# A change to a kernel

A Trainium2 kernel in raw Bass. Each change is traced through the code before it is run; then its result is given, and at the end why.

## The inputs

From the reference program:

~~~python
D_MODEL = 1024
BATCH = 1
SEQ = 256
DEPTH = 2
CTX_LEN = 256
GRID_W = 64
HEAD_DIM = 64
D_MIX = D_MODEL
SSD_WIDTH = 3 * D_MIX // 8
SSD_HEADS = SSD_WIDTH // HEAD_DIM
SSD_GROUPS = 2
SSD_STATE = 64
SSD_CHUNK = 128
HYENA_WIDTH = D_MIX // 4
HYENA_ORDER = 2
HYENA_BANDS = 16
HYENA_POS_DIM = 1 + 2 * HYENA_BANDS
HYENA_FILTER_HIDDEN = 64
MLSTM_WIDTH = D_MIX - SSD_WIDTH - HYENA_WIDTH
MLSTM_HEADS = MLSTM_WIDTH // HEAD_DIM
MLSTM_CHUNK = 128
SHORT_CONV = 3
N_GROUPS = 4
EXPERTS_PER_GROUP = 8
N_EXPERTS = N_GROUPS * EXPERTS_PER_GROUP
TOP_K_IN_GROUP = 2
EXPERT_HIDDEN = 256
N_MOD = 6
EPS = 1e-6
SSD_CONV_CH = SSD_WIDTH + 2 * SSD_GROUPS * SSD_STATE
IN_SIZES = (SSD_WIDTH, SSD_CONV_CH, 2 * SSD_HEADS, (HYENA_ORDER + 1) * HYENA_WIDTH,
            2 * MLSTM_WIDTH, MLSTM_WIDTH, MLSTM_WIDTH, 4 * MLSTM_HEADS)
IN_COLS = sum(IN_SIZES)
kernel_name = 'hybrid_ssd_hyena_mlstm_hmoe_dit'
~~~

The reference program's inputs, by name, type and shape:

~~~text
x: float32 [1, 256, 1024]
c: float32 [1, 1024]
ctx: float32 [1, 256, 1024]
c_ctx: float32 [1024]
w_mod: float32 [2, 1024, 6144]
b_mod: float32 [2, 6144]
norm1_w: float32 [2, 1024]
norm2_w: float32 [2, 1024]
w_in: float32 [2, 1024, 3364]
w_out: float32 [2, 1024, 1024]
ssd_conv_w: float32 [2, 3, 640]
ssd_conv_b: float32 [2, 640]
ssd_dt_bias: float32 [2, 2, 6]
ssd_a_log: float32 [2, 2, 6]
ssd_d: float32 [2, 6]
ssd_norm_w: float32 [2, 384]
hy_conv_w: float32 [2, 3, 768]
hy_conv_b: float32 [2, 768]
hy_pos_w1: float32 [2, 33, 64]
hy_pos_b1: float32 [2, 64]
hy_pos_w2: float32 [2, 64, 64]
hy_pos_b2: float32 [2, 64]
hy_pos_w3: float32 [2, 64, 1024]
hy_freq: float32 [2, 64]
hy_decay: float32 [2, 2, 2, 256]
hy_skip: float32 [2, 2, 256]
ml_conv_w: float32 [2, 3, 768]
ml_conv_b: float32 [2, 768]
ml_gate_b: float32 [2, 2, 2, 6]
ml_norm_w: float32 [2, 384]
grp_router_w: float32 [2, 1024, 4]
grp_router_b: float32 [2, 4]
exp_router_w: float32 [2, 1024, 32]
exp_router_b: float32 [2, 32]
moe_w_gate: float32 [2, 4, 8, 1024, 256]
moe_w_up: float32 [2, 4, 8, 1024, 256]
moe_w_down: float32 [2, 4, 8, 256, 1024]
final_norm_w: float32 [1024]
~~~

## The kernel

This version passes the check below. Parts that the changes do not touch are left out, as marked.

~~~python
from contextlib import ExitStack
import concourse.bass as bass
from concourse import mybir
import numpy as np
F32 = mybir.dt.float32
U32 = mybir.dt.uint32
I32 = mybir.dt.int32
BF16 = mybir.dt.bfloat16
ALU = mybir.AluOpType
ACT = mybir.ActivationFunctionType
AX = mybir.AxisListType
P = 128
D = 1024
KB = D // P
L = 256
DEPTH = 2
NT = 4
# ... lines 18 to 21 left out
MIXW = HEADS * HD
# ... lines 23 to 26 left out
N_GROUPS, PER_GROUP = 4, 8
EXPERTS = N_GROUPS * PER_GROUP
# ... lines 29 to 36 left out
NEG = -1.0e30
# ... lines 38 to 45 left out
MORE_ITEMS = 8
assert MORE_ITEMS >= (MOST_PAIRS - EXPERTS) // P
ITEMS = EXPERTS + MORE_ITEMS
AHEAD = 3
FILTER_AFTER = [("qk", 0), ("qk", 2), ("qk", 4), ("xbc", 0), ("xbc", 2)]
NOWHERE = 4096.0
# ... lines 52 to 61 left out
MOD_FIRST = range(2 * D // 256)
# ... lines 63 to 65 left out
class Tally:
# ... lines 67 to 76 left out
    def due(self, name, turns_back=0):
        assert self.first or name in self.at, name
        sem, value = self.at.get(name, ("dve_done", 1000))
        if self.turn is not None and ("in", self.turn[0], name) in self.at:
            tag, i = self.turn
            per = self.at.get(("per", tag, sem), 1)
            return self.sems[sem], i * per + (value - turns_back * per)
        return self.sems[sem], value
# ... lines 85 to 91 left out
def build(nc, A, out, at, first):
    tally = Tally(at, first)
    tick, due = tally.tick, tally.due
    with ExitStack() as ctx:
# ... lines 96 to 100 left out
        pe_done, act_done, dve_done = sem("pe_done"), sem("act_done"), sem("dve_done")
        consts_in, x_in, norm_in, out_written = sem("consts_in"), sem("x_in"), sem("norm_in"), sem("out_written")
        params_in = [sem(f"params{l}_in") for l in range(DEPTH)]
        slot_in = [sem(f"slot{s}_in") for s in range(EXPERT_SLOTS)]
        route_in = [sem(f"route{l}_in") for l in range(DEPTH)]
# ... lines 106 to 109 left out
        more_pe = [sem(f"more_pe{l}") for l in range(DEPTH)]
        more_act = [sem(f"more_act{l}") for l in range(DEPTH)]
        more_dve = [sem(f"more_dve{l}") for l in range(DEPTH)]
        more_rows_in = [sem(f"more_rows{l}_in") for l in range(DEPTH)]
        more_rows_out = [sem(f"more_rows{l}_out") for l in range(DEPTH)]
        more_weights = [sem(f"more_weights{l}_in") for l in range(DEPTH)]
# ... lines 116 to 120 left out
        ones = sb("ones", P)
# ... lines 122 to 149 left out
        grow = sb("grow", 2 * D)
        small = sb("small", 64)
# ... lines 152 to 155 left out
        ztok, otok = zotok[:, 0:NT * MIXW], zotok[:, NT * MIXW:]
# ... lines 157 to 159 left out
        xtok = sb("xtok", NT * 512)
        ktok = sb("ktok", NT * MIXW)
        ysum = sb("ysum", NT * MIXW)
        hsum = sb("hsum", NT * MIXW)
# ... lines 164 to 182 left out
        bmod_v = bmod[:, :].rearrange("p (l m k) -> p l m k", l=DEPTH, m=6)
# ... lines 184 to 190 left out
        modc_v = modc[:, :].rearrange("p (l m k s) -> p l m k s", l=DEPTH, m=6, s=2)
        ab_v = ab[:, :].rearrange("p (n k s) -> p n k s", n=4, s=2)
        grow_v = grow[:, :].rearrange("p (s d) -> p s d", s=2)
# ... lines 194 to 197 left out
        o_v = otok[:, :].rearrange("p (t c) -> p t c", t=NT)
        va_v = vaug[:, :].rearrange("p (t h c) -> p t h c", t=NT, h=HEADS)
        xtok_v = xtok[:, :].rearrange("p (t c) -> p t c", t=NT)
        ktok_v = ktok[:, :].rearrange("p (t c) -> p t c", t=NT)
        ys_v = ysum[:, :].rearrange("p (t c) -> p t c", t=NT)
        hs_v = hsum[:, :].rearrange("p (t c) -> p t c", t=NT)
# ... lines 204 to 214 left out
        hid_a, hid_b, hid_c = (hsum[:, 256 * r:256 * r + 256] for r in range(3))
        sc_v = wv[:, :].rearrange("p (u j n) -> p u j n", u=2, j=4)
        xdt, xde, ve, nds = wx[:, 0:384], wx[:, 384:768], wx[:, 768:1158], big[:, 3072:3462]
        rlm_v = grow[:, 0:2 * 2 * 384].rearrange("p (u j i n) -> p u j i n", u=2, j=2, i=3)
        ve_v = ve.rearrange("p (h c) -> p h c", h=HEADS)
        nds_v = nds.rearrange("p (h c) -> p h c", h=HEADS)
        zt_v = ysum[:, 0:1024].rearrange("p (t n) -> p t n", t=2)
        yf_v = wv[:, 0:2048].rearrange("p (b n) -> p b n", b=4)
# ... lines 223 to 228 stand in the diff
        item_hot = xtok[:, 2 * NT * P:2 * NT * (P + 3 * ITEMS)].rearrange("p (n v i) -> p n v i", n=2 * NT, v=3)
        weight_of = ztok[:, 0:44]
        token_of, pair_of = ztok[:, 64:64 + 44].bitcast(U32), ztok[:, 128:128 + 44].bitcast(U32)
        more_expert, more_flag = ztok[:, 192:192 + MORE_ITEMS].bitcast(I32), ztok[:, 208:209].bitcast(I32)
        rows_v = xn_v
        rowsT_v = qkT[:, 0:2 * D].rearrange("p (u k n) -> p u k n", u=2, k=KB)
# ... lines 235 to 237 left out
        res_v = hyT[:, 0:2 * D].rearrange("p (u n) -> p u n", u=2)
# ... lines 239 to 247 left out
        def _(sp):
# ... lines 249 to 258 left out
            def fetch(group, dst, src):
                with nc.allow_non_contiguous_dma(reason="small parameters"):
                    sp.dma_start(dst, src).then_inc(tally.sems[group], tick(group, (group,), by=16))
            def parameters(l):
# ... lines 263 to 295 left out
                for c, name in enumerate(("hy_pos_b1", "hy_pos_b2", "hy_freq")):
                    fetch(g, hcol[0:FH, c:c + 1], A[name][l].unsqueeze(1))
# ... lines 298 to 301 left out
            for name, t in (("ident", ident), ("mask", big[:, 0:2 * P]), ("sel", sel), ("keep", keep),
# ... lines 303 to 306 left out
            for l in range(DEPTH):
# ... lines 308 to 310 left out
            def modulation(l, n):
                wm = A["w_mod"][l].rearrange("(p k) n -> p k n", k=KB)
                weight(("mod", l, n), wm[:, :, 256 * n:256 * n + 256], KB)
            for l in range(DEPTH):
# ... lines 315 to 317 left out
                if l == 0:
                    for n in MOD_FIRST:
                        modulation(0, n)
# ... lines 321 to 325 left out
                        weight((name, l, q), win[:, :, c0 + 256 * q:c0 + 256 * q + w], KB)
                for n in range(MOD_FIRST.stop, MOD_SLOTS):
                    modulation(l, n)
# ... lines 329 to 341 stand in the diff
                body = 3 * PER_BODY
                def expert_src(j, e):
                    w = (wgt, wup, wdn)[j % 3]
# ... lines 345 to 378 left out
                if l + 1 < DEPTH:
# ... lines 380 to 403 left out
        def _(pe):
            def product(name):
                n = len(products)
                products.append(name)
                at[("bank", name)] = n % BANKS
                if n >= BANKS:
                    pe.wait_ge(*due(("read", products[n - BANKS])))
                return banks[n % BANKS]
            def made(name, *also):
                return tick("pe_done", ("made", name), *also)
            def mm(o, a, b, s=True, e=True, **k):
                return nc.tensor.matmul(o, a, b, start=s, stop=e, **k)
# ... lines 416 to 421 left out
            def modulation(l, n):
                m, q = n // 4, n % 4
                b = product(("mod", l, n))
                pe.wait_ge(*due(("load", ("mod", l, n))))
                w = slot(("mod", l, n), KB)
                for k in range(KB):
                    last = mm(b[0:2, 0:256], cond_v[:, k, :], w[:, k, :], k == 0, k == KB - 1)
                last.then_inc(pe_done, made(("mod", l, n), ("used", ("mod", l, n))))
                if q % 2:
                    b = product(("modc", l, m, q // 2))
                    pe.wait_ge(*due(("modrow", l, n)))
                    for k in range(KB):
                        last = nc.tensor.transpose(b[0:64, 2 * k:2 * k + 2], modrow(l, n)[0:2, k::KB], ident[0:2, 0:2])
                    last.then_inc(pe_done, made(("modc", l, m, q // 2)))
            def next_mods(part):
                if l + 1 < DEPTH:
                    for n in MOD_FIRST[2 * part:2 * part + 2]:
                        modulation(l + 1, n)
            for l in range(DEPTH):
# ... lines 441 to 465 left out
                def filter_step(n):
                    if n == 0:
                        b = product(("hid1", l))
                        mm(b[0:FH, 0:L], w1[0:POS, :], feats[0:POS, :]).then_inc(pe_done, made(("hid1", l)))
                    elif n == 1:
                        b = product(("hid2", l))
                        pe.wait_ge(*due(("sin", l, 0)))
                        mm(b[0:FH, 0:L], w2[0:FH, :], hid_c[0:FH, :]).then_inc(pe_done, made(("hid2", l)))
                    elif n == 2:
                        for t in range(2):
                            for e in range(2):
                                b = product(("taps", l, t, e))
                                pe.wait_ge(*due(("sin", l, 1)))
                                mm(b[:, :], hid_c[0:FH, t * P:(t + 1) * P], w3[0:FH, 512 * e:512 * e + 512]).then_inc(pe_done, made(("taps", l, t, e)))
# ... lines 480 to 534 left out
                for c in range(NT):
# ... lines 536 to 540 left out
                    last.then_inc(pe_done, made(("xtok", l, c)))
# ... lines 542 to 555 left out
                mm(b[:, :], ones[:, :], MX).then_inc(pe_done, made(("dcb", l)))
                stage_end(l, "inproj")
                units = [(i, d, i if d == 0 else BACK[i]) for i in range(NT) for d in range(2)]
                def weights_of(u):
# ... lines 560 to 571 left out
                    for g in range(2):
                        b = product(("cb", l, u, g))
                        mm(b[:, 0:P], xbc_v[64 * g:64 * g + 64, 3, ck], xbc_v[64 * g:64 * g + 64, 4, ck]).then_inc(pe_done, made(("cb", l, u, g)))
# ... lines 575 to 580 left out
                def outputs_of(u):
                    i, d, c = units[u]
                    ck = slice(c * P, (c + 1) * P)
                    if c >= t0:
# ... lines 585 to 596 left out
                        if i > 0:
                            b = product(("yi", l, u))
                            pe.wait_ge(*due(("state", l, u - 2)))
                            mm(b[:, 0:384], xbc_v[:, 4, ck], sst_v[:, d, :]).then_inc(pe_done, made(("yi", l, u)))
# ... lines 601 to 626 left out
                for t in range(t0, NT):
# ... lines 628 to 633 left out
                    b = product(("ymt", l, t))
# ... lines 635 to 640 left out
                streams = range(0 if l == 0 else 1, 2)
                for o in range(2):
                    for s in streams:
                        b = product(("hz", l, o, s))
# ... lines 645 to 650 left out
                    for n, mat in enumerate((dftc_v[:, :, 0:P], dftn_v[:, 1, :, :], dftc_v[:, :, P:L],
                                             dfts_v[:, :, P:L])):
                        b = product(("zf", l, o, n))
                        pe.wait_ge(*due(("zt", l, o)))
                        for t in range(2):
                            last = mm(b[:, n0:512], mat[:, t, :], zt_v[:, t, n0:512], t == 0, t == 1)
                        last.then_inc(pe_done, made(("zf", l, o, n)))
                    for n in MOD_HYENA[o]:
                        modulation(l, n)
                    for c in range(2):
                        b = product(("yt", l, o, c))
                        pe.wait_ge(*due(("yf", l, o)))
                        for s in streams:
                            for q in range(4):
                                inv = invc_v if q < 2 else invs_v
                                last = mm(b[:, s * L:(s + 1) * L], yf_v[:, q, s * L + c * P:s * L + (c + 1) * P],
                                          inv[:, q % 2, :], q == 0, q == 3)
                        last.then_inc(pe_done, made(("yt", l, o, c)))
                stage_end(l, "hyena")
                for s in streams:
# ... lines 671 to 677 stand in the diff
                    for half in range(2):
                        b = product(("out", l, t, half))
                        for q in range(2):
                            w = slot(("wout", l, 2 * half + q), KB)
                            for k in range(KB):
                                last = mm(b[:, 256 * q:256 * q + 256], yT_v[:, k, t * P:(t + 1) * P], w[:, k, :],
                                          k == 0, k == KB - 1)
                        used = [("used", ("wout", l, q)) for q in range(4)] if (t, half) == (NT - 1, 1) else []
                        last.then_inc(pe_done, made(("out", l, t, half), *used))
                stage_end(l, "outproj")
                next_mods(0)
                for k in range(KB):
                    for s in streams:
                        b = product(("h2", l, k, s))
# ... lines 692 to 695 left out
                b = product(("router", l))
                pe.wait_ge(*due(("h2T", l, "act")))
                pe.wait_ge(*due(("h2T", l, "dve")))
                for t in range(t0, NT):
                    for k in range(KB):
                        last = mm(b[:, t * 36:t * 36 + 36], hT_v[:, k, t * P:(t + 1) * P], rw_v[:, k, :],
                                  k == 0, k == KB - 1)
                last.then_inc(pe_done, made(("router", l)))
                for t in range(t0, NT):
                    for half in range(2):
                        b = product(("h2 rows", l, t, half))
                        for k in range(4):
# ... lines 708 to 714 stand in the diff
                for t in range(t0, NT):
                    for before in range(t0, t):
                        mm(b[:, 32 * t:32 * t + 32], ones[:, :], chosen_v[:, before, :], before == t0, False)
                    mm(b[:, 32 * t:32 * t + 32], tri, chosen_v[:, t, :], t == t0, True)
# ... lines 719 to 737 stand in the diff
                before = dict(tally.count)
                with pe.Fori(0, BODIES) as i:
                    tally.turn = (tag, i)
                    for n, (what, j, *half) in enumerate(TURN):
# ... lines 742 to 749 left out
                        if what == "gathered":
                            if half[0] == 0:
                                pe.wait_ge(*due(("rows", l, j)))
                            for k in range(4):
                                c0 = (4 * half[0] + k) * P
# ... lines 755 to 767 stand in the diff
                            pe.wait_ge(*due(("hid", l, j)))
                            for f in range(2):
                                last = nc.tensor.transpose(b[:, f * P:(f + 1) * P], hid_v[:, j % 2, f * P:(f + 1) * P],
                                                           ident[:, :])
                        else:
                            key = ("expert", l, 3 * j + 2)
                            if half[0] == 0:
# ... lines 775 to 779 left out
                            for f in range(2):
                                last = mm(b[:, :], hidT_v[:, j % 2, f * P:(f + 1) * P],
                                          w[:, f, 512 * half[0]:512 * half[0] + 512], f == 0, f == 1)
# ... lines 783 to 791 left out
                with pe.If(pe.value_load(more_flag[0:1, :], min_val=0, max_val=MORE_ITEMS) != 0):
                    pe.nop().then_inc(more_pe[l], 1)
                    with pe.Fori(0, MORE_ITEMS) as i:
# ... lines 795 to 801 left out
                        for y in range(2):
                            for k in range(KB):
                                last = mm(banks[2][:, EH * y:EH * y + EH], rowsT_v[:, 0, k, :], slot_v(y, KB)[:, k, :],
# ... lines 805 to 820 left out
            def step(ins, *names):
                ins.then_inc(done, tick(sem_name, ("own", who), *names))
                eng.wait_ge(*due(("own", who)))
            def bank(name):
                return banks[at[("bank", name)]]
# ... lines 826 to 832 left out
        def _(pool):
# ... lines 834 to 841 left out
            for l in range(DEPTH):
# ... lines 843 to 849 left out
                pool.wait_ge(*due(("item tables", l)))
                tag = ("moe", l)
                for j in range(4):
                    take(j, token_of[:, j:j + 1]).then_inc(pool_done, tick("pool_done", ("indices", l)))
# ... lines 854 to 859 left out
                with pool.Fori(0, BODIES) as i:
                    tally.turn = (tag, i)
                    for j in range(PER_BODY):
                        if j:
                            pool.wait_ge(*due(("made", ("turn", l, TURN.index(("gathered", j - 1, 1))))))
                            pool.wait_ge(*due(("gather index", l, j - 1)))
                        else:
                            pool.wait_ge(*due(("made", ("turn", l, TURN.index(("gathered", PER_BODY - 1, 1)))), 1))
                            pool.wait_ge(*due(("gather index", l, PER_BODY - 1), 1))
                        u = (j + AHEAD) % 4
                        take(4 + j, pair_of[:, bass.ds(i * PER_BODY + j, 1)]).then_inc(
# ... lines 871 to 876 left out
                        take(j, token_of[:, bass.ds(i * PER_BODY + j + 4, 1)]).then_inc(
# ... lines 878 to 900 left out
        def _(act):
            step, bank, stage_end = consumer("act", act, "act_done")
            def fn(o, i, f, *names, **k):
                step(nc.scalar.activation(o, i, f, **k), *names)
# ... lines 905 to 913 left out
            def next_rows(part):
                if l + 1 < DEPTH:
                    for n in MOD_FIRST[2 * part:2 * part + 2]:
                        mod_rows(l + 1, n)
            for l in range(DEPTH):
# ... lines 919 to 981 left out
                for c in range(NT):
                    act.wait_ge(*due(("made", ("xtok", l, c))))
# ... lines 984 to 1042 left out
                streams = range(0 if l == 0 else 1, 2)
                for o in range(2):
                    for s in streams:
# ... lines 1046 to 1053 left out
                for s in streams:
                    for q in range(2):
                        act.wait_ge(*due(("made", ("grow", l, 0, s, q))))
                        b = bank(("grow", l, 0, s, q))
                        fn(grow_v[:, s, :].rearrange("p (j k) -> p k j", k=KB)[:, 4 * q:4 * q + 4, :], b[:, :].rearrange(
                            "p (k j) -> p k j", k=4), ACT.Copy, ("read", ("grow", l, 0, s, q)), ("grow in", l, 0, s))
                stage_end(l, "outproj")
                square_sums(2, x_v)
                next_rows(0)
# ... lines 1063 to 1067 left out
                           scale=ab_v[:, 2, k, 1:2], bias=ab_v[:, 3, k, 1:2])
                step(nc.scalar.activation(small[:, 40:41], small[:, 4:5], ACT.Copy), ("h2T", l, "act"))
                for t in range(t0, NT):
                    for half in range(2):
# ... lines 1072 to 1099 stand in the diff
                                act.wait_ge(*due(("made", ("turn", l, TURN.index(("gate up", j - 2))))))
                            else:
                                act.wait_ge(*due(("made", ("turn", l, TURN.index(("gate up", j + 2)))), 1))
                            act.wait_ge(*due(("made", name)))
                            fn(rowsT_v[:, j % 2, 4:8, :], bank(name)[:, :].rearrange("p (k n) -> p k n", k=4), ACT.Copy,
                               ("read", name), ("rowsT", l, j, 1))
                        elif what == "gate up":
# ... lines 1107 to 1111 left out
                            fn(sg_v[:, j % 2, :], bank(name)[:, 0:EH], ACT.Silu, ("sg", l, j))
                        else:
# ... lines 1114 to 1118 left out
                            fn(res_v[:, j % 2, 512:1024], bank(name)[:, :], ACT.Copy, ("read", name),
                               ("result", l, j, "act"), scale=weight_of[:, bass.ds(i * PER_BODY + j, 1)])
                tally.looped(tag, before, BODIES)
                stage_end(l, "moe")
                with act.If(act.value_load(more_flag[0:1, :], min_val=0, max_val=MORE_ITEMS) != 0):
                    with act.Fori(0, MORE_ITEMS) as i:
                        act.wait_ge(more_pe[l], i * MORE_PRODUCTS + 3)
                        nc.scalar.activation(sg_v[:, 0, :], banks[2][:, 0:EH], ACT.Silu).then_inc(more_act[l], 1)
            t0 = 2
            for t in range(2, NT):
                act.wait_ge(*due(("x updated", DEPTH - 1, t)))
                fn(hsum[:, 0:D], x_v[:, t, :], ACT.Square, ("ss", "f", t), accum_out=small[:, t:t + 1])
            act.wait_ge(*due(("rinv", "f")))
            fn(small[:, 4:8], small[:, 4:8], ACT.Sqrt, ("rstd", "f"), ("fnw free",))
        @block.vector
        def _(dve):
            step, bank, stage_end = consumer("dve", dve, "dve_done")
            V = nc.vector
            def ts(o, a, s1, s2, op0, op1, *names):
                step(V.tensor_scalar(o, a, s1, s2, op0, op1) if op1 is not None else
                     V.tensor_scalar(o, a, s1, None, op0), *names)
            def tt(o, a, b, op, *names):
                step(V.tensor_tensor(o, a, b, op), *names)
            def stt(o, a, s, b, op0, op1, *names):
                step(V.scalar_tensor_tensor(o, a, s, b, op0, op1), *names)
            def copy(o, a, *names):
                step(V.tensor_copy(o, a), *names)
# ... lines 1146 to 1170 left out
            def next_columns(part):
                if l + 1 < DEPTH:
                    mod_columns(l + 1, 2 * part + 1)
            for l in range(DEPTH):
                t0 = 0 if l == 0 else 2
                n0 = t0 * P
                streams = range(0 if l == 0 else 1, 2)
# ... lines 1178 to 1379 left out
                def combine(u):
                    i, d, c = units[u]
                    if c >= t0:
# ... lines 1383 to 1408 left out
                        den = small[:, 54:60]
# ... lines 1410 to 1493 left out
                step(V.memset(small[:, 60:61], 0.0), ("hy z", l, 0))
                n = 512 - n0
                ns = len(streams)
                for o in range(2):
                    hc = hf_v[:, 0, o * L:(o + 1) * L]
                    def filt(k):
                        return hf_v[:, k, o * L:(o + 1) * L].unsqueeze(1).broadcast_to([P, ns, L])
# ... lines 1501 to 1517 left out
                    for c in range(2):
# ... lines 1519 to 1521 left out
                        ts(ht1[:, n0:512], b[:, n0:512], small[:, 44 + 2 * o + c:45 + 2 * o + c], None, MUL, None,
                           ("read", ("yt", l, o, c)))
                        stt(ht1[:, n0:512], z, pcol[:, 74 + 2 * o + c:75 + 2 * o + c], ht1[:, n0:512], MUL, ADD)
# ... lines 1525 to 1527 left out
                            dst = dst.rearrange("p (r w) -> p w r", r=ROWS)
                            a, g_ = (q.rearrange("p (w r) -> p w r", r=ROWS) for q in (a, g_))
                        tt(dst, a, g_, MUL, ("hy z", l, o + 1))
# ... lines 1531 to 1540 stand in the diff
                for t in range(t0, NT):
                    for half in range(2):
                        cs_ = slice(512 * half, 512 * half + 512)
                        dve.wait_ge(*due(("made", ("out", l, t, half))))
                        b = bank(("out", l, t, half))
                        dve.wait_ge(*due(("grow in", l, 0, t // 2)))
                        tt(ysum[:, 0:512], b[:, :], grow_v[:, t // 2, cs_], MUL, ("read", ("out", l, t, half)))
# ... lines 1548 to 1550 left out
                norm(2, t0)
                next_columns(0)
                for k in range(KB):
                    dve.wait_ge(*due(("made", ("h2", l, k, 1))))
# ... lines 1555 to 1560 stand in the diff
                tt(R[:, t0:, :], b[:, t0 * 36:144].rearrange("p (t n) -> p t n", n=36),
                   rb[:, :].unsqueeze(1).broadcast_to([P, NT - t0, 36]), ADD, ("read", ("router", l)))
                if t0:
                    step(V.memset(ysum[:, 0:72], 0.0))
                scr = ysum[:, 256:1024]
                def pick(vals, n, mx, mask, w):
                    step(V.tensor_reduce(mx, vals, AX.X, MAX))
                    im = iom[:, 0:n].unsqueeze(1).broadcast_to([P, NT, n])
                    tt(mask, vals, mx.unsqueeze(2).broadcast_to([P, NT, n]), ALU.is_equal)
                    tt(mask, mask, im, MUL)
                    step(V.tensor_reduce(w, mask, AX.X, MIN))
                    tt(mask, im, w.unsqueeze(2).broadcast_to([P, NT, n]), ALU.is_equal)
                def area(a, n):
                    return scr[:, a:a + NT * n].rearrange("p (t n) -> p t n", t=NT)
                gmax, gsum, tmp4 = small[:, 54:58], small[:, 60:64], ysum[:, 1024:1028]
                gmask = area(0, 4)
                pick(R[:, :, 0:4], 4, gmax, gmask, tmp4)
                ge = otok[:, 0:16].rearrange("p (t n) -> p t n", t=NT)
                tt(ge, R[:, :, 0:4], gmax.unsqueeze(2).broadcast_to([P, NT, 4]), SUB, ("r1", l))
# ... lines 1580 to 1602 stand in the diff
                step(V.reciprocal(den, den))
                tt(m2, den, otok[:, 16:20], MUL)
                nt = NT - t0
                taken = [0]
                def room(n):
                    taken[0] += n
                    return ktok[:, taken[0] - n:taken[0]]
                def tiles(n):
                    return room(nt * n).rearrange("p (t n) -> p t n", t=nt)
                rank, blk, item, tmp = tiles(32), tiles(32), tiles(32), tiles(32)
                count, more, upto, first_of = room(32), room(32), room(32), room(32)
                slot_of, item_of = room(8), room(8)
# ... lines 1615 to 1617 left out
                copy(rank, b[:, 32 * t0:P].rearrange("p (t n) -> p t n", n=32))
                copy(count, b[:, P:P + 32], ("read", ("rank", l)))
                ts(more, count, float(P), None, ALU.is_gt, None)
                stt(more, count, 2.0 * P, more, ALU.is_gt, ADD)
                stt(more, count, 3.0 * P, more, ALU.is_gt, ADD)
                step(V.tensor_tensor_scan(upto, ones[:, 0:32], more, 0.0, MUL, ADD))
                tt(first_of, upto, more, SUB)
                step(V.tensor_tensor(tmp[:, 0, :], first_of, items[:, 0:32], SUB))
                ts(tmp[:, 0, :], tmp[:, 0, :], EXPERTS - 1.0, None, ADD, None)
                ts(blk, rank, float(P), None, ALU.is_ge, None)
                stt(blk, rank, 2.0 * P, blk, ALU.is_ge, ADD)
                stt(blk, rank, 3.0 * P, blk, ALU.is_ge, ADD)
                stt(rank, blk, -1.0 * P, rank, MUL, ADD)
                tt(item, blk, tmp[:, 0:1, :].broadcast_to([P, nt, 32]), ADD)
# ... lines 1632 to 1647 stand in the diff
                def over(a):
                    return a.unsqueeze(1).broadcast_to([P, MORE_ITEMS, 32])
                tt(each, numbers, over(first_of), ALU.is_ge)
                tt(also, numbers, over(upto), ALU.is_lt)
                tt(each, each, also, MUL)
                tt(each, each, over(items[:, 0:32]), MUL)
                step(V.tensor_reduce(slot_of, each, AX.X, ADD))
# ... lines 1655 to 1672 stand in the diff
                with dve.Fori(0, BODIES) as i:
# ... lines 1674 to 1680 stand in the diff
                                dve.wait_ge(*due(("made", ("turn", l, TURN.index(("gate up", j - 2))))))
# ... lines 1682 to 1689 stand in the diff
                            else:
                                dve.wait_ge(*due(("made", ("turn", l, TURN.index(("hidden", j + 2)))), 1))
                            dve.wait_ge(*due(("made", name)))
                            dve.wait_ge(*due(("sg", l, j)))
                            tt(hid_v[:, j % 2, :], sg_v[:, j % 2, :], bank(name)[:, EH:2 * EH], MUL,
                               ("read", name), ("hid", l, j))
                        elif what == "hidden":
# ... lines 1697 to 1701 left out
                            copy(hidT_v[:, j % 2, :], bank(name)[:, 0:EH], ("read", name), ("hidT", l, j))
                        else:
# ... lines 1704 to 1708 left out
                            ts(res_v[:, j % 2, 0:512], bank(name)[:, :], weight_of[:, bass.ds(i * PER_BODY + j, 1)],
# ... lines 1710 to 1712 left out
                with dve.If(dve.value_load(more_flag[0:1, :], min_val=0, max_val=MORE_ITEMS) != 0):
                    with dve.Fori(0, MORE_ITEMS) as i:
                        dve.wait_ge(more_pe[l], i * MORE_PRODUCTS + 2)
                        V.tensor_copy(rowsT_v[:, 0, 0:4, :], banks[0][:, :].rearrange("p (k n) -> p k n", k=4)).then_inc(more_dve[l], 1)
                        V.tensor_copy(rowsT_v[:, 0, 4:8, :], banks[1][:, :].rearrange("p (k n) -> p k n", k=4)).then_inc(more_dve[l], 1)
# ... lines 1718 to 1722 left out
                        for half in range(2):
                            V.tensor_scalar(res_v[:, 0, 512 * half:512 * half + 512], banks[4 + half][:, :],
                                            weight_of[:, bass.ds(i + EXPERTS, 1)], None, MUL).then_inc(more_dve[l], 1)
                    dve.wait_ge(more_dve[l], MORE_ITEMS * MORE_DVE)
            residual(DEPTH - 1)
# ... lines 1728 to 1734 left out
def constants():
# ... lines 1736 to 1738 left out
    mask = np.stack([np.where(s_gt_l, NEG, 0.0), np.where(s_gt_l.T, NEG, 0.0)], 1)
# ... lines 1740 to 1767 left out
    c = dict(ident=np.eye(P), mask=mask, sel=sel, keep=keep, dftc=tp(cos), dfts=tp(sin), dftn=dftn,
             invc=tp(ic), invs=tp(is_), feats=feats, tcol=tcol,
             tri=p[:, None] < p[None, :], iota=np.tile(p, (P, 1)), items=np.tile(np.arange(ITEMS), (P, 1)),
             pair_no=p[:, None] + 1 + P * np.arange(2 * NT)[None, :], iom=np.tile(np.arange(EXPERTS) - 99.0, (P, 1)))
# ... lines 1772 to 1792 left out
~~~

## The check

Each version is built for the chip and then run in the instruction-level simulator with its race detector on. The run must end, and the outputs must be finite and agree with the reference within bounds. A version can fail by a data race, a semaphore race, a deadlock, NaN or inf, wrong values, a read of memory that it has not written, or a refusal by the build. The simulator fills memory that was never written with NaN and refuses most reads of bytes that still belong to an earlier tile.

## Change 1, to the kernel above

~~~diff
--- before.py
+++ after.py
@@ -223,6 +223,7 @@
         ht1, ht2 = hsum[:, 0:512], hsum[:, 512:1024]
         chosen_v = ysum[:, 1088:1088 + NT * EXPERTS].rearrange("p (t e) -> p t e", t=NT)
         decays = hfilt[:, 1024:1024 + 4 * HYW]
+        diag_v = (hsum[:, 0:D], xtok[:, 0:D])
         tri, iota = hfilt[:, 0:P], hfilt[:, P:2 * P]
         items, pair_no = hfilt[:, 2 * P:2 * P + ITEMS], hfilt[:, 2 * P + ITEMS:2 * P + ITEMS + 2 * NT]
         slot_hot = xtok[:, 0:2 * NT * P].rearrange("p (n s) -> p n s", n=2 * NT)
@@ -329,13 +330,13 @@
                 wo = A["w_out"][l].rearrange("(k p) n -> p k n", p=P)
                 for q in range(4):
                     weight(("wout", l, q), wo[:, :, 256 * q:256 * q + 256], KB)
-                if l + 1 < DEPTH:
-                    for n in MOD_FIRST:
-                        modulation(l + 1, n)
                 for who in ("pe", "act", "dve"):
                     sp.wait_ge(*due(("end", who, l, "hyena")))
                 for name, dst in (("tri", tri), ("iota", iota), ("items", items), ("pair_no", pair_no)):
                     fetch(f"route{l}_in", dst, A["const_" + name])
+                if l + 1 < DEPTH:
+                    for n in MOD_FIRST:
+                        modulation(l + 1, n)
                 wgt = A["moe_w_gate"][l].rearrange("g e (p k) f -> (g e) p k f", k=KB)
                 wup = A["moe_w_up"][l].rearrange("g e (p k) f -> (g e) p k f", k=KB)
                 wdn = A["moe_w_down"][l].rearrange("g e (f p) d -> (g e) p f d", p=P)
@@ -671,7 +672,7 @@
                     for q in range(2):
                         b = product(("grow", l, 0, s, q))
                         pe.wait_ge(*due(("gdiag", l, 0, s)))
-                        mm(b[:, :], ones[:, :], hsum[:, 512 * q:512 * q + 512]).then_inc(pe_done, made(("grow", l, 0, s, q)))
+                        mm(b[:, :], ones[:, :], diag_v[s][:, 512 * q:512 * q + 512]).then_inc(pe_done, made(("grow", l, 0, s, q)))
                 for q in range(4):
                     pe.wait_ge(*due(("load", ("wout", l, q))))
                 for t in range(t0, NT):
@@ -708,7 +709,11 @@
                             last = nc.tensor.transpose(b[:, k * P:(k + 1) * P], hT_v[:, 4 * half + k, t * P:(t + 1) * P],
                                                        ident[:, :])
                         last.then_inc(pe_done, made(("h2 rows", l, t, half)))
-                next_mods(1)
+                for s in streams:
+                    for q in range(2):
+                        b = product(("grow", l, 1, s, q))
+                        pe.wait_ge(*due(("gdiag", l, 1, s)))
+                        mm(b[:, :], ones[:, :], diag_v[s][:, 512 * q:512 * q + 512]).then_inc(pe_done, made(("grow", l, 1, s, q)))
                 b = product(("rank", l))
                 pe.wait_ge(*due((f"route{l}_in",)))
                 pe.wait_ge(*due(("chosen", l)))
@@ -719,19 +724,15 @@
                 for t in range(t0, NT):
                     last = mm(b[:, P:P + 32], ones[:, :], chosen_v[:, t, :], t == t0, t == NT - 1)
                 last.then_inc(pe_done, made(("rank", l)))
+                next_mods(1)
                 next_mods(2)
                 b = product(("tables", l))
                 combos = [y * NT + t for y in range(2) for t in range(t0, NT)]
                 for n in combos:
-                    pe.wait_ge(*due(("one-hot", l, n)))
+                    pe.wait_ge(*due(("one-hot", l, n // NT)))
                     last = mm(b[:, 0:3 * ITEMS], slot_hot[:, n, :], item_hot[:, n, :, :], n == combos[0], n == combos[-1])
                 last.then_inc(pe_done, made(("tables", l)))
                 next_mods(3)
-                for s in streams:
-                    for q in range(2):
-                        b = product(("grow", l, 1, s, q))
-                        pe.wait_ge(*due(("gdiag", l, 1, s)))
-                        mm(b[:, :], ones[:, :], hsum[:, 512 * q:512 * q + 512]).then_inc(pe_done, made(("grow", l, 1, s, q)))
                 stage_end(l, "router")
                 base = len(products)
                 tag = ("moe", l)
@@ -755,13 +756,14 @@
                                 last = nc.tensor.transpose(b[:, k * P:(k + 1) * P], rows_v[:, j, c0:c0 + P], ident[:, :])
                         elif what == "gate up":
                             pe.wait_ge(*due(("rowsT", l, j, 0)))
-                            pe.wait_ge(*due(("rowsT", l, j, 1)))
                             for y in range(2):
                                 key = ("expert", l, 3 * j + y)
                                 used.append(("used", key))
                                 pe.wait_ge(*due(("load", key)))
                                 w = slot(key, KB)
                                 for k in range(KB):
+                                    if (y, k) == (0, 4):
+                                        pe.wait_ge(*due(("rowsT", l, j, 1)))
                                     last = mm(b[:, EH * y:EH * y + EH], rowsT_v[:, j % 2, k, :], w[:, k, :],
                                               k == 0, k == KB - 1)
                         elif what == "hidden":
@@ -1072,28 +1074,27 @@
                         act.wait_ge(*due(("made", ("h2 rows", l, t, half))))
                         fn(xn_v[:, t, 512 * half:512 * half + 512], bank(("h2 rows", l, t, half))[:, :], ACT.Copy,
                            ("read", ("h2 rows", l, t, half)), ("h2 staged", l, t))
-                next_rows(1)
-                act.wait_ge(*due(("r1", l)))
-                fn(otok[:, 0:16], otok[:, 0:16], ACT.Exp, ("r2", l))
-                act.wait_ge(*due(("r3", l)))
-                fn(otok[:, 16:20], otok[:, 16:20], ACT.Exp, ("r4", l))
-                next_rows(2)
-                next_rows(3)
                 for s in streams:
                     for q in range(2):
                         act.wait_ge(*due(("made", ("grow", l, 1, s, q))))
                         b = bank(("grow", l, 1, s, q))
                         fn(grow_v[:, s, :].rearrange("p (j k) -> p k j", k=KB)[:, 4 * q:4 * q + 4, :], b[:, :].rearrange(
                             "p (k j) -> p k j", k=4), ACT.Copy, ("read", ("grow", l, 1, s, q)), ("grow in", l, 1, s))
+                act.wait_ge(*due(("r1", l)))
+                fn(otok[:, 0:16], otok[:, 0:16], ACT.Exp, ("r2", l))
+                act.wait_ge(*due(("r3", l)))
+                fn(otok[:, 16:20], otok[:, 16:20], ACT.Exp, ("r4", l))
+                next_rows(1)
+                next_rows(2)
+                next_rows(3)
                 stage_end(l, "router")
                 tag = ("moe", l)
                 before = dict(tally.count)
                 with act.Fori(0, BODIES) as i:
                     tally.turn = (tag, i)
-                    fn(small[:, 41:42], small[:, 40:41], ACT.Silu)
                     for n, (what, j, *half) in enumerate(TURN):
                         name = ("turn", l, n)
-                        if what == "hidden" or half == [0]:
+                        if what == "hidden" or half == [0] or (what, j) == ("gathered", 0):
                             continue
                         if what == "gathered":
                             if j >= 2:
@@ -1531,10 +1532,7 @@
                 stage_end(l, "hyena")
                 def gate_diagonals(n):
                     for s in streams:
-                        if s != streams[0]:
-                            for q in range(2):
-                                dve.wait_ge(*due(("made", ("grow", l, n, s - 1, q))))
-                        tt(hsum[:, 0:1024].rearrange("p (k j) -> p k j", k=KB),
+                        tt(diag_v[s].rearrange("p (k j) -> p k j", k=KB),
                            ident[:, :].unsqueeze(1).broadcast_to([P, KB, P]),
                            modc_v[:, l, 3 * n + 2, :, 1 - s:2 - s].broadcast_to([P, KB, P]), MUL, ("gdiag", l, n, s))
                 gate_diagonals(0)
@@ -1555,6 +1553,7 @@
                     b = bank(("h2", l, k, 1))
                     ts(hT_v[:, k, L:2 * L], b[:, 0:L], ab_v[:, 2, k, 0:1], ab_v[:, 3, k, 0:1], MUL, ADD,
                        ("read", ("h2", l, k, 1)), ("h2T", l, "dve"))
+                gate_diagonals(1)
                 R = ysum[:, 0:144].rearrange("p (t n) -> p t n", t=NT)
                 dve.wait_ge(*due(("made", ("router", l))))
                 b = bank(("router", l))
@@ -1580,23 +1579,19 @@
                 E = area(16, 32)
                 pen = area(144, 4)
                 ts(pen, gmask, -NEG, NEG, MUL, ADD)
-                for t in range(NT):
-                    e4 = E[:, t, :].rearrange("p (g e) -> p g e", g=N_GROUPS)
-                    tt(e4, R[:, t, 4:36].rearrange("p (g e) -> p g e", g=N_GROUPS),
-                       gmask[:, t, :].unsqueeze(2).broadcast_to([P, N_GROUPS, PER_GROUP]), MUL)
-                    tt(e4, e4, pen[:, t, :].unsqueeze(2).broadcast_to([P, N_GROUPS, PER_GROUP]), ADD)
+                E4, R4 = (a.rearrange("p t (g e) -> p t g e", g=N_GROUPS) for a in (E, R[:, :, 4:36]))
+                tt(E4, R4, gmask.unsqueeze(3).broadcast_to([P, NT, N_GROUPS, PER_GROUP]), MUL)
+                tt(E4, E4, pen.unsqueeze(3).broadcast_to([P, NT, N_GROUPS, PER_GROUP]), ADD)
                 m1, m2 = ysum[:, 1032:1036], ysum[:, 1036:1040]
                 k1, k2 = area(160, 32), area(288, 32)
                 pick(E, 32, m1, k1, tmp4)
                 stt(E, k1, 2 * NEG, E, MUL, ADD)
                 pick(E, 32, m2, k2, tmp4)
+                tt(chosen_v[:, t0:, :], k1[:, t0:, :], k2[:, t0:, :], ADD, ("chosen", l))
                 dve.wait_ge(*due(("r2", l)))
                 tt(otok[:, 16:20], m2, m1, SUB, ("r3", l))
                 step(V.tensor_reduce(gsum, ge, AX.X, ADD))
                 dve.wait_ge(*due(("r4", l)))
-                next_columns(1)
-                chosen = chosen_v[:, t0:, :]
-                tt(chosen, k1[:, t0:, :], k2[:, t0:, :], ADD, ("chosen", l))
                 den = ysum[:, 1040:1044]
                 ts(den, otok[:, 16:20], 1.0, None, ADD, None)
                 tt(den, den, gsum, MUL)
@@ -1632,16 +1627,35 @@
                 ts(blk, blk, 0.5, None, ALU.is_gt, None)
                 tt(item, item, blk, MUL)
                 tt(item, item, items[:, 0:32].unsqueeze(1).broadcast_to([P, nt, 32]), ADD)
-                for y, (mask, share) in enumerate(((k1, den), (k2, m2))):
+                for y, mask in enumerate((k1, k2)):
                     for val, to in ((rank, slot_of), (item, item_of)):
                         tt(tmp, val, mask[:, t0:, :], MUL)
                         step(V.tensor_reduce(to[:, y * 4 + t0:y * 4 + 4], tmp, AX.X, ADD))
-                    for t in range(t0, NT):
-                        n = y * NT + t
-                        ts(slot_hot[:, n, :], iota, slot_of[:, n:n + 1], None, ALU.is_equal, None)
-                        for v, value in enumerate((share[:, t:t + 1], pair_no[:, t:t + 1], pair_no[:, n:n + 1])):
-                            ts(item_hot[:, n, v, :], items, item_of[:, n:n + 1], value, ALU.is_equal, MUL,
-                               *([("one-hot", l, n)] if v == 2 else []))
+                for q in range(2):
+                    dve.wait_ge(*due(("made", ("grow", l, 1, 1, q))))
+                for y, share in enumerate((den, m2)):
+                    n = slice(y * NT + t0, y * NT + NT)
+                    def wide(a, width):
+                        return a.unsqueeze(2).broadcast_to([P, nt, width])
+                    tt(slot_hot[:, n, :], iota.unsqueeze(1).broadcast_to([P, nt, P]), wide(slot_of[:, n], P),
+                       ALU.is_equal)
+                    hot = item_hot[:, n, :, :]
+                    tt(hot[:, :, 0, :], items.unsqueeze(1).broadcast_to([P, nt, ITEMS]), wide(item_of[:, n], ITEMS),
+                       ALU.is_equal)
+                    tt(hot[:, :, 1, :], hot[:, :, 0, :], wide(pair_no[:, t0:NT], ITEMS), MUL)
+                    tt(hot[:, :, 2, :], hot[:, :, 0, :], wide(pair_no[:, n], ITEMS), MUL)
+                    tt(hot[:, :, 0, :], hot[:, :, 0, :], wide(share[:, t0:NT], ITEMS), MUL, ("one-hot", l, y))
+                next_columns(1)
+                dve.wait_ge(*due(("made", ("tables", l))))
+                b = bank(("tables", l))
+                step(V.memset(weight_of, 0.0))
+                copy(weight_of[:, 0:ITEMS], b[:, 0:ITEMS])
+                which = room(44)
+                for v, table in ((1, token_of), (2, pair_of)):
+                    step(V.memset(which, NOWHERE))
+                    ts(which[:, 0:ITEMS], b[:, v * ITEMS:(v + 1) * ITEMS], 0.5, NOWHERE, ALU.is_lt, MUL)
+                    stt(which[:, 0:ITEMS], b[:, v * ITEMS:(v + 1) * ITEMS], -1.0, which[:, 0:ITEMS], ADD, ADD)
+                    copy(table, which, ("item tables", l), *([("read", ("tables", l))] if v == 2 else []))
                 each = room(MORE_ITEMS * 32).rearrange("p (j e) -> p j e", j=MORE_ITEMS)
                 also = room(MORE_ITEMS * 32).rearrange("p (j e) -> p j e", j=MORE_ITEMS)
                 numbers = iota[:, 0:MORE_ITEMS].unsqueeze(2).broadcast_to([P, MORE_ITEMS, 32])
@@ -1655,18 +1669,7 @@
                 copy(more_expert, slot_of)
                 copy(more_flag, upto[:, 31:32])
                 next_columns(2)
-                dve.wait_ge(*due(("made", ("tables", l))))
-                b = bank(("tables", l))
-                step(V.memset(weight_of, 0.0))
-                copy(weight_of[:, 0:ITEMS], b[:, 0:ITEMS])
-                which = room(44)
-                for v, table in ((1, token_of), (2, pair_of)):
-                    step(V.memset(which, NOWHERE))
-                    ts(which[:, 0:ITEMS], b[:, v * ITEMS:(v + 1) * ITEMS], 0.5, NOWHERE, ALU.is_lt, MUL)
-                    stt(which[:, 0:ITEMS], b[:, v * ITEMS:(v + 1) * ITEMS], -1.0, which[:, 0:ITEMS], ADD, ADD)
-                    copy(table, which, ("item tables", l), *([("read", ("tables", l))] if v == 2 else []))
                 next_columns(3)
-                gate_diagonals(1)
                 stage_end(l, "router")
                 tag = ("moe", l)
                 before = dict(tally.count)
@@ -1674,7 +1677,7 @@
                     tally.turn = (tag, i)
                     for n, (what, j, *half) in enumerate(TURN):
                         name = ("turn", l, n)
-                        if half == [1]:
+                        if half == [1] and (what, j) != ("gathered", 0):
                             continue
                         if what == "gathered":
                             if j >= 2:
@@ -1682,8 +1685,9 @@
                             else:
                                 dve.wait_ge(*due(("made", ("turn", l, TURN.index(("gate up", j + 2)))), 1))
                             dve.wait_ge(*due(("made", name)))
-                            copy(rowsT_v[:, j % 2, 0:4, :], bank(name)[:, :].rearrange("p (k n) -> p k n", k=4),
-                                 ("read", name), ("rowsT", l, j, 0))
+                            copy(rowsT_v[:, j % 2, 4 * half[0]:4 * half[0] + 4, :],
+                                 bank(name)[:, :].rearrange("p (k n) -> p k n", k=4),
+                                 ("read", name), ("rowsT", l, j, half[0]))
                         elif what == "gate up":
                             if j >= 2:
                                 dve.wait_ge(*due(("made", ("turn", l, TURN.index(("hidden", j - 2))))))
~~~

### Trace

**Step 1. Hunks in order.**
- H1: `diag_v = (hsum[:, 0:D], xtok[:, 0:D])`, a new view.
- H2 (SP): the route fetches, with their hyena waits, now precede the next layer's `modulation` loads.
- H3 (PE): the gate product reads `diag_v[s]`.
- H4 (PE): the `grow` n=1 products move ahead of `rank`; `next_mods(1)` leaves.
- H5 (PE): `next_mods(1)` follows `rank`; the one-hot wait is keyed by `n // NT`; the old grow block goes.
- H6 (PE): the wait for `rowsT` half 1 moves to (y, k) = (0, 4).
- H7 (ACT): grow copies precede the Exps, `next_rows(1)` follows them, the Silu on `small[:, 41:42]` goes, and ("gathered", 0) is skipped.
- H8 (DVE): `gate_diagonals` loses its wait.
- H9: `gate_diagonals(1)` runs before `R`.
- H10: `E4` is built in two instructions; `chosen` is earlier.
- H11: one-hots are wide; the tables block is earlier.
- H12: the old tables block and `gate_diagonals(1)` go.
- H13–14 (DVE): both halves of ("gathered", 0) are copied.

**Step 2. SP order.** Can the hyena wait starve PE? Loads that PE needs up to `stage_end(l, "hyena")` include `modulation(l, n)` for n = 8 up, and these stay ahead of the wait. PE uses wout after that stage end, and wout is already issued. The weight sequence itself is unchanged: wout, next mods, experts. PE now waits `route{l}_in` for `rank` before `next_mods(1)`. The route fetches now come before any next-mod load that might wait for a ring slot, so there is no cycle.

**Step 3. The removed wait in `gate_diagonals`.** It kept the s=1 diagonal from overwriting hsum while PE read s=0. Now s=0 uses hsum and s=1 uses xtok columns 0..1023, so the two writes are disjoint. In layer 1 `streams` is {1}, so only xtok is written. For n=0, xtok's SSD uses lie before the hyena stage; DVE has waited on later PE products such as `("yt", l, 1, c)`, and PE matmuls complete in program order, as the Trainium skill's TensorE page states. Some uses of xtok are in left-out lines; no printed hyena line reads it.

**Step 4. n=1 writes against n=0 reads.** Does PE still read the n=0 diagonals? In the residual DVE waits `("grow in", l, 0, t // 2)`. ACT ticks that after `made(("grow", l, 0, s, q))` for q = 0 and 1. In layer 0, t = 0..3 covers both streams; in layer 1, t = 2, 3 covers s=1. All n=0 reads are therefore over. ACT's `square_sums(2, x_v)` may use hsum as its output; it follows the grow copies on ACT, and `norm(2, t0)` on DVE must consume those sums before `gate_diagonals(1)`. The norm body is left out.

**Step 5. Is `modc_v[:, l, 5]` ready that early?** FIFO weight loading puts all `modulation(l, n)` loads before wout, so PE has done them by then. The DVE column lines are left out. Printed `next_columns` calls handle l+1 only, so none of the calls moved past this point supplies the value.

**Step 6. `grow_v` overwritten early.** ACT writes it after PE's product, which waits `("gdiag", l, 1, s)`. DVE issues that after all residual reads of `grow_v`, each of which `step` waits for. The next reader is the MoE residual. Could modulation rows share grow? In the old code `next_rows(0)` on ACT ran alongside DVE's residual reads of grow, and that version passes, so those rows are not there.

**Step 7. slot_hot over diag_v[1].** `slot_hot` is xtok 0..1023, exactly the s=1 diagonal. DVE now has `dve.wait_ge(*due(("made", ("grow", l, 1, 1, q))))` for q = 0, 1 before the first one-hot. Stream 1 exists in both layers. `item_hot` spans 1024..1983 (8 × 3 × 40 = 960), clear of the diagonal and within 2048.

**Step 8. PE, ACT and DVE cycle.** Take layer 0 with eight banks. Number router 0, h2 rows 1..8, grow 9..12, rank 13. Row 8 waits for the router read, which DVE makes after `gate_diagonals(1)`, and that waits on no row product. Grow 9 waits for row 1's read, which ACT does before its grow copies. Then rank; DVE posts `chosen` before waiting `r2`, and ACT reaches r2 after grow, so nothing circles.

After rank: mod2 14, mod3 15, modc 16, mod4 17, mod5 18, modc 19, tables 20, mod6 21, mod7 22, modc 23. The row evacuations of mod2 to mod5 follow r4 on ACT and need no DVE work after r3. Modc 16 is read by `next_columns(1)`, after the one-hots and before the tables wait. Tables 20 waits for read 12, done by ACT. Modc 19 is read by `next_columns(2)` after the tables. PE reaches tables without it. With six banks, tables waits for 14 and mod7 for 16; both are available too.

**Step 9. Router arithmetic.** `E4` and `R4` have free shape (4, 4, 8), R with t stride 36; `gmask.unsqueeze(3)` has stride 0 on e. Is that legal? The skill describes `s3s3d3_tt` as three 3-D patterns and operands as start plus step/count pairs with partitions carried separately; three free dims fit, and g, e merge in E and R. The values match the old per-t loop. `chosen` needs only k1 and k2, final after the second `pick`, and its area 1088..1215 misses m1, m2 and den.

**Step 10. Wide one-hots.** For layer 1, y=1: `n = slice(6, 8)`, nt = 2, and slot_of and item_of columns 6..7 were written by `to[:, y * 4 + t0:y * 4 + 4]`. `share[:, 2:4]`, `pair_no[:, 2:4]` and `pair_no[:, 6:8]` equal the old scalars. Plane 0 holds the mask until planes 1 and 2 are made, then takes share in place. The tick `("one-hot", l, y)` is last; PE uses n // 4 = 0 for n = 2, 3 and 1 for 6, 7. All names match.

**Step 11. Tables before `more_flag`.** ktok use: 512 + 128 + 16 + 44 + 512 = 1212, within NT*MIXW, whichever order `room` is called in. `slot_of` is rewritten after the one-hots on the same engine with waits. `("item tables", l)` no longer implies that `more_flag` is written. PE reads the flag after MoE turns that waited for DVE's `rowsT`, and those copies follow the flag. ACT gets it through PE's gate up products. How Pool and SP read it is left out; Pool's loop waits on PE turns, which depend on DVE's loop as well.

**Step 12. MoE split.** ACT skips both halves of ("gathered", 0); DVE takes half 0, then half 1, writing k 0..3 and 4..7, each ticking `read` and `rowsT`. The overwrite of slot 0 waits for gate up 2 of the previous turn on every half, which also covers ACT's j=2 half. In the first trip that wait subtracts one turn; a middle or last trip uses i × per. PE touches k=4 only after `rowsT` half 1; y=1 follows it. All engines keep TURN order, so no cycle arises. The dropped Silu wrote a scratch column that no printed line reads.

**Step 13. Weighing.** No printed line yields a fault. The riskiest new access is the s=1 diagonal in xtok, overwritten by `slot_hot`; the added `made(("grow", l, 1, 1, q))` wait closes it. Residual risk lies in left-out flag readers on SP and Pool, and in hidden scratch sharing with hsum. The forecast is a pass.

Verdict before the run: it passes the check (chance of passing: 82 in 100).

### Result

The version passed the check.

## Why change 1 passed

A near version deadlocked:

~~~text
DeadlockException: Deadlock detected!
simulate(): machine quiescent with 9 timeline(s) still parked — deadlock:
  Core 0: PE waits for SP, SP waits for PE.
  The program has branches, so an instruction said to be still to come may never run.
  Core 0: PE is stuck at I-2542 (EventSemaphore, just before kernel.py:416): route0_in (Sem115) is 0 and must be >= 64. SP I-205 (DMACopy, kernel.py:262) would add 16, but comes 3 instructions after I-199, where SP is stuck; 3 more instructions would add to it.
[cut]
~~~

From that version to this one:

~~~diff
--- before.py
+++ after.py
@@ -331,11 +331,11 @@
                 for q in range(4):
                     weight(("wout", l, q), wo[:, :, 256 * q:256 * q + 256], KB)
-                if l + 1 < DEPTH:
-                    for n in MOD_FIRST:
-                        modulation(l + 1, n)
                 for who in ("pe", "act", "dve"):
                     sp.wait_ge(*due(("end", who, l, "hyena")))
                 for name, dst in (("tri", tri), ("iota", iota), ("items", items), ("pair_no", pair_no)):
                     fetch(f"route{l}_in", dst, A["const_" + name])
+                if l + 1 < DEPTH:
+                    for n in MOD_FIRST:
+                        modulation(l + 1, n)
                 wgt = A["moe_w_gate"][l].rearrange("g e (p k) f -> (g e) p k f", k=KB)
                 wup = A["moe_w_up"][l].rearrange("g e (p k) f -> (g e) p k f", k=KB)
~~~

The easiest place to break was SP's queue order against PE's new order. PE now runs `rank` before `next_mods(1)`, and `rank` first does `pe.wait_ge(*due((f"route{l}_in",)))`. Four fetches of 16 each make the 64 it needs.

In the near version SP issues `for n in MOD_FIRST: modulation(l + 1, n)`, eight loads, before those fetches. Its message shows PE at `route0_in (Sem115) is 0 and must be >= 64`, SP parked at I-199 ahead of I-205, and SP waiting for PE. The wait at I-199 is cut. Likely it is a weight-slot wait on a block that PE releases only through `made(("mod", l, n), ("used", ...))` inside `next_mods(1)` or later, which stands behind `rank`.

Change 1 puts the hyena waits and the `fetch(f"route{l}_in", ...)` loop ahead of those loads. The hyena waits need only `stage_end(l, "hyena")`, which PE, ACT and DVE reach before the router. So the fetches no longer depend on a slot freed after `rank`. In the old kernel `next_mods(1)` stood before `rank`, so PE could free slots first.

The rule is from the code and the message: instructions on one queue are met in order, so a wait cannot depend on what stands behind it on both queues.

On a chip. No chip run of this version is shown, and a pass in the simulator leaves that open.

The trace in hindsight. The forecast was right. Step 2 decided it: it saw that `rank` waits for `route{l}_in` before `next_mods(1)`, and that the fetches now precede any next-mod load that "might wait for a ring slot". The near run confirms that order as needed.

No step's conclusion proves false here, but one reason in step 6 is doubtful. On ACT `next_rows(0)` stands behind `square_sums(2, x_v)`; if that waits for the updated `x_v`, as the printed final norm does, then `next_rows(0)` ran after DVE's residual reads of grow and not alongside them, and the old pass does not show by that route that the rows lie outside grow. Recounted: `item_hot` 960 columns, ending at 1983, and ktok 1212 columns.

Step 13 ranked the xtok diagonal as riskiest; the near run shows the SP order was at least as fragile. Steps 3, 4, 5, 6 and 11 leaned partly on left-out lines (xtok uses, the norm body, modulation rows and columns, flag readers), and step 8 on an assumed count of banks. The pass settles these for the simulator's run only.

To carry over. When a consumer's wait is moved ahead of work that frees buffer slots, check that the producer's queue issues the awaited DMA before any load that may wait for one of those slots.
